# A change to a kernel

A Trainium2 kernel in raw Bass. Each change is traced through the code before it is run; then its result is given, and at the end why.

## The inputs

From the reference program:

~~~python
D_MODEL = 2048
BATCH = 1
SEQ = 256
DEPTH = 1
CHUNK = 64
EPS = 1e-6
S5_GROUPS = 32
S5_GROUP_DIM = 16
S5_WIDTH = S5_GROUPS * S5_GROUP_DIM
S5_STATE = 64
S5_DT_MIN = 1e-3
S5_DT_MAX = 1e-1
HG_HEADS = 6
HG_DK = 128
HG_DV = 128
HG_KEY_WIDTH = HG_HEADS * HG_DK
HG_WIDTH = HG_HEADS * HG_DV
ML_HEADS = 4
ML_DH = 192
ML_WIDTH = ML_HEADS * ML_DH
ML_CONV = 4
MIX_WIDTH = S5_WIDTH + HG_WIDTH + ML_WIDTH
N_BRANCH = 3
FFN_DIM = 5632
FFN_CONV = 3
IN_WIDTHS = (S5_WIDTH,
             HG_KEY_WIDTH, HG_KEY_WIDTH,
             HG_WIDTH, HG_WIDTH,
             ML_WIDTH, ML_WIDTH, ML_WIDTH,
             ML_HEADS, ML_HEADS,
             N_BRANCH * D_MODEL)
IN_TOTAL = 12040
_first_inputs = first_inputs
_narrow_inputs = first_inputs
Q_BLOCK = 128
D_PLE = 256
POOL_WIDTH = D_MODEL // 2
POOL_WINDOWS = (2, 4, 8, 16)
POOL_GROUPS = len(POOL_WINDOWS)
POOL_GROUP_WIDTH = POOL_WIDTH // POOL_GROUPS
V_HEAD = 128
MLA_HEADS = (D_MODEL // 2) // V_HEAD
QK_NOPE = 128
def setup_inputs(seed=0):
    out = dict(first_inputs(seed))
    for name, value in second_inputs(seed + 1).items():
        if name != "x":
            out[name + "_2"] = value
    return out
def setup_inputs(seed=0):
    import zlib
    import numpy as np
    out = dict(_drawn_inputs(seed))
    spreads = {}
    factors = {'mix_norm_gain_2': 8.0,
     'pool_scale_2': 7.062,
     'q_lat_gain_2': 8.0,
     'kv_lat_gain_2': 8.0,
     'w_uq_2': 4.839,
     'w_ukv_2': 3.541,
     'q_norm_gain_2': 8.0,
     'k_norm_gain_2': 8.0,
     'ffn_norm_gain_2': 8.0,
     'expert_u_2': 2.759,
     'ple_norm_gain_2': 64.0,
     'p_2': 3.546,
     'w_ple_gate_2': 5.296,
     'w_ple_proj_2': 3.546}
    for name, (base, spread) in spreads.items():
        noise = np.random.default_rng([zlib.crc32(name.encode()), seed]).standard_normal(out[name].shape)
        drawn = base * np.exp(spread * noise) if base else spread * noise
        out[name] = __import__('jax').numpy.asarray(drawn.astype(out[name].dtype))
    for name, factor in factors.items():
        out[name] = (out[name] * factor).astype(out[name].dtype)
    return out
~~~

## The kernel

This version passes the check below. Parts that the changes do not touch are left out, as marked.

~~~python
from contextlib import ExitStack
import numpy as np
import concourse.bass as bass
from concourse import mybir
F32 = mybir.dt.float32
F32R = mybir.dt.float32r
I32 = mybir.dt.int32
U32 = mybir.dt.uint32
ALU = mybir.AluOpType
ACT = mybir.ActivationFunctionType
AX = mybir.AxisListType
P = 128
T = 256
D = 2048
KD = D // P
# ... lines 16 to 21 left out
MH, MD = 4, 192
FT = 44
# ... lines 24 to 26 left out
NK = 128
# ... lines 28 to 35 left out
PANELS = {}
# ... lines 37 to 42 left out
    PANELS[_name] = _n
# ... lines 44 to 61 left out
def is_split(n):
    return any(split and first <= n < end for first, end, split in RUNS)
# ... lines 64 to 91 left out
OUT = {}
# ... lines 93 to 95 left out
    OUT[_name] = _n
# ... lines 97 to 104 left out
class Count:
    def __init__(self, eng, sem):
        self.eng, self.sem, self.base, self.i, self.per, self.k = eng, sem, 0, None, 0, 0
    def value(self):
        return self.base + self.k if self.i is None else self.i * self.per + (self.base + self.k)
    def mark(self, ins):
        ins.then_inc(self.sem, 1)
        self.k += 1
    def link(self, ins):
        self.mark(ins)
        self.eng.wait_ge(self.sem, self.value())
    def enter(self, i, per):
        self.base, self.k, self.i, self.per = self.base + self.k, 0, i, per
    def leave(self, times):
        assert self.k == self.per, (self.k, self.per)
        self.base, self.k, self.i = self.base + times * self.per, 0, None
def two_blocks_kernel(nc, xT, stream, params, consts, mixc, pT, pos, outT):
    ctx = ExitStack()
    with ctx:
        def sem(name):
            return ctx.enter_context(nc.semaphore(name))
        def sb(name, shape, dt=F32):
            return ctx.enter_context(nc.sbuf_tensor(name, shape, dt))
# ... lines 128 to 136 left out
            pass
        whi, wlo = (sb(name, [P, D], F32R) for name in ("whi", "wlo"))
# ... lines 139 to 151 stand in the diff
            return arena1[0:parts, at:at + n]
        def area2(at, n, parts=P):
            assert at + n <= ARENA2, (at, n)
            return arena2[0:parts, at:at + n]
        def area3(at, n, parts=P):
            assert at + n <= ARENA2 + KD * T, (at, n)
            return arena3[0:parts, at:at + n]
# ... lines 159 to 168 left out
        z2, y2 = area2(0, 17 * T), area2(W1 - 4096, KD * T)
        def z2t(k, n=1):
            return z2[:, k * T:(k + n) * T]
# ... lines 172 to 178 left out
        ZU, ZQ, ZF, ZI, ZG, ZC, ZV, ZO, ZIF, ZGA, ZGB = 0, 4, 10, 16, 22, 28, 34, 40, 46, 47, 63
# ... lines 180 to 198 left out
        men = area(W1 + 5384, T)
        mden = area(W1 + 5640, T)
# ... lines 201 to 207 stand in the diff
        posi = area2(at2 + 14336 + 5 * T, T, 64).bitcast(I32)
        pb = [qn, kn, qrope]
# ... lines 210 to 214 left out
        A = area3(0, NK * T)
        q2 = area3(0, 16 * T)
# ... lines 217 to 227 left out
        etm = area3(SCR + 13312, 3 * T)
        gsum = area3(SCR + 14080, 16)
# ... lines 230 to 239 stand in the diff
        w_hi = sem("w_hi")
        w_lo_pool, w_lo_dve = sem("w_lo_pool"), sem("w_lo_dve")
        quarter_used = sem("quarter_used")
        x_hi = sem("x_hi")
        x_lo_pool, x_lo_dve = sem("x_lo_pool"), sem("x_lo_dve")
        tile_hi, tile_lo = sem("tile_hi"), sem("tile_lo")
        res_parked, res_back = sem("res_parked"), sem("res_back")
        panel_done = sem("panel_done")
        evac_done = sem("evac_done")
# ... lines 249 to 251 left out
        S = {k: sem(k) for k in (
# ... lines 253 to 255 left out
            "hg_sc", "hg_masked", "hg_vt", "hg_vtc", "hg_o", "hg_oc", "hg_sq", "hg_ss", "hg_ms", "hg_rt",
# ... lines 257 to 263 stand in the diff
            "pp_out", "pp_ev", "out_ready")}
        def quarters(a, g):
            return a[:, g * QUARTER:(g + 1) * QUARTER]
        def turn(i, per, v):
            return v if i is None else i * per + v
        def wait_landed(eng, n, half, i=None, per=0):
            eng.wait_ge(landed[2 * (n % SLOTS) + half], turn(i, 16 * per // SLOTS, 16 * (n // SLOTS + 1)))
        def high_parts(act, n, i=None, per=0):
            s, before = split_index(n), split_before(n)
            for g in range(4):
                if g % 2 == 0:
                    wait_landed(act, n, g // 2, i, per)
                if before is not None and g < 3:
                    act.wait_ge(quarter_used, turn(i, 3 * per, 3 * (s - 1) + g + 1))
                elif before is not None:
                    act.wait_ge(panel_done, turn(i, per, before + 1))
                act.activation(quarters(whi, g), quarters(ring[:, n % SLOTS, :], g), ACT.Copy).then_inc(w_hi, 1)
        def rests(eng, n, i=None, per=0):
            first, done = (0, w_lo_pool) if eng is nc.gpsimd else (1, w_lo_dve)
            for g in (first, first + 2):
                eng.wait_ge(w_hi, turn(i, 4 * per, 4 * split_index(n) + g + 1))
                eng.tensor_tensor(quarters(wlo, g), quarters(ring[:, n % SLOTS, :], g), quarters(whi, g).bitcast(F32),
                                  ALU.subtract).then_inc(done, 1)
        def rests_loop(eng, n, count):
            turns = count // 4 if count >= 8 else 0
            if turns:
                with eng.Fori(0, turns) as i:
                    for j in range(4):
                        rests(eng, n + j, i, 4)
            for j in range(4 * turns, count):
# ... lines 294 to 304 stand in the diff
        def _(sp):
            def fill(n, half=None, i=None):
# ... lines 307 to 310 left out
            def refill(n, split, i=None):
                if not split:
                    sp.wait_ge(panel_done, turn(i, 2, n - 1))
# ... lines 314 to 326 left out
            for first, end, split in RUNS:
                first, end = first + SLOTS, min(end + SLOTS, NPANELS)
                turns = (end - first) // 2 if end - first >= 4 else 0
# ... lines 330 to 335 left out
            for q in range(4):
                sp.wait_ge(S["out_ready"], 4 * q + 4)
                sp.dma_start(outT[:, q * 4 * T:(q + 1) * 4 * T], res[:, q * 4 * T:(q + 1) * 4 * T]).then_inc(out_st, 16)
            sp.wait_ge(out_st, 64)
            sp.wait_ge(res_parked, 16)
        @block.tensor
        def _(pe):
            def arrive(n, i=None, per=0):
                for half in range(2):
                    wait_landed(pe, n, half, i, per)
            def slot(n, k, m=P, rows=slice(0, P)):
                return ring[rows, n % SLOTS, k * P:k * P + m]
            def project(n, p, src, i=None, pern=0, perp=0, norm=None):
                arrive(n, i, pern)
                if i is not None:
                    pe.wait_ge(evac_done, i * perp + (p - 3))
                elif p >= 4:
                    pe.wait_ge(evac_done, p - 3)
# ... lines 354 to 357 left out
                                   start=(k == 0), stop=(k == KD - 1))
# ... lines 359 to 369 stand in the diff
                    quarter_ready(n, g, i, 4)
# ... lines 371 to 378 stand in the diff
                    project_split(n, p, name)
                done = 1 if name else 0
                turns = (count - done) // 4
# ... lines 382 to 386 left out
            def project_loop(n, p, count, src, first=None):
                done = 4 if p == 0 else 0
                turns = (count - done) // 4
# ... lines 390 to 398 left out
            def square_quarter(r, sq, tiles, q, bank=4, i=None):
                pe.wait_ge(rms_sq, turn(i, 1, 4 * r + q + 1))
# ... lines 401 to 420 left out
            def accumulate_all(n, count, tiles_before):
                def one(k, i=None, first=False, end=False):
                    pe.wait_ge(tile_lo, turn(i, 4, tiles_before + k + 1))
# ... lines 424 to 430 stand in the diff
                turns = (count - 2) // 4
                with pe.Fori(0, turns) as i:
# ... lines 433 to 440 left out
            pe.wait_ge(panel_done, PANELS["s5"])
            pe.sem_inc(panel_done, 1)
            def s5_inputs(g):
                pe.wait_ge(evac_done, g + 1)
# ... lines 445 to 500 left out
            def hg_output(h):
# ... lines 502 to 504 left out
                pe.matmul(ps[:, 5, P:T], hvt[:, 0:P], hms[:, T:T + P], start=False, stop=True,
                          skip_group_check=True).then_inc(S["hg_o"], 1)
# ... lines 507 to 516 left out
            for h in range(HG):
                mm = pe.matmul(ps[:, 4 + h // 2, (h % 2) * T:(h % 2 + 1) * T], ones, zt(ZF + h), start=True, stop=True,
                               skip_group_check=True)
# ... lines 520 to 523 left out
            for c in range(2 * MH):
                h, half = c % MH, c // MH
# ... lines 526 to 694 left out
            def at_scores(h):
# ... lines 696 to 700 left out
                for b in range(2):
                    out = bank[:, b * P:b * P + P + b * P]
                    pe.matmul(out, q[:, b * P:(b + 1) * P], k[:, 0:P + b * P], start=True, stop=False, skip_group_check=True)
                    mm = pe.matmul(out, qq[0:64, b * P:(b + 1) * P], kk[0:64, 0:P + b * P], start=False, stop=True,
                                   skip_group_check=True)
                mm.then_inc(S["at_s"], 1)
            def at_values(h):
# ... lines 708 to 718 left out
                pe.matmul(ps[:, 7, P:T], vtm[:, 1024 + h * P:1024 + (h + 1) * P], pt[u][:, T:3 * P], start=False, stop=True,
                          skip_group_check=True).then_inc(S["at_o"], 1)
# ... lines 721 to 783 left out
        def _(dve):
            step = Count(dve, dve_step)
            evac = Count(dve, evac_done)
            L = step.link
            N = {}
            def tell(name, ins):
                if name not in N:
                    N[name] = Count(dve, S[name])
                N[name].link(ins)
            def tt(out, a, b, op):
                return dve.tensor_tensor(out, a, b, op)
            def ts(out, a, s1, s2, op0, op1=None):
                return dve.tensor_scalar(out, a, s1, s2, op0) if op1 is None else dve.tensor_scalar(out, a, s1, s2, op0, op1)
            def stt(out, a, s, b, op0, op1):
                return dve.scalar_tensor_tensor(out, a, s, b, op0, op1)
            rms_c = {k: Count(dve, s) for k, s in (("ms", rms_ms), ("out", rms_out))}
            def normalise(r, src, dst, gain, tiles, bank=4):
# ... lines 801 to 804 left out
                for k in range(tiles):
                    c = slice(k * T, (k + 1) * T)
                    last = stt(dst[:, c], src[:, c], pc(gain, k), rstd[:], ALU.mult, ALU.mult)
# ... lines 808 to 817 left out
            def add_residual(p, count):
                for j in range(4):
# ... lines 820 to 834 stand in the diff
            dve.wait_ge(x_in, 16)
# ... lines 836 to 858 left out
            for half in range(2):
                wait_landed(dve, n, half)
# ... lines 861 to 966 left out
            for k in range(6):
# ... lines 968 to 970 left out
                for d in range(1, 4):
                    last = stt(w[:, d:T], x[:, 0:T - d], pc("conv_w", (3 - d) * 6 + k), w[:, d:T], ALU.mult, ALU.add)
# ... lines 973 to 1023 left out
            def merge(m, i=None):
                v = (lambda c, per: c if i is None else i * per + c)
                gate = (lambda k: zt(k + m) if i is None else z[:, bass.ds(i * (4 * T) + (k + m) * T, T)])
                out = merged[:, m * T:(m + 1) * T] if i is None else merged[:, bass.ds(i * (4 * T) + m * T, T)]
                a, b = ps[:, 4 + 2 * (m % 2), 0:T], ps[:, 4 + 2 * (m % 2), T:2 * T]
                dve.wait_ge(panel_done, v(PANELS["merge"] + 2 * m + 2, 8))
                L(tt(mg[0], a, gate(ZGA), ALU.mult))
                L(tt(mg[1], b, gate(ZGB), ALU.mult))
                dve.wait_ge(evac_done, v(OUT["gc"] + m + 1, 4))
# ... lines 1033 to 1048 left out
            dve.wait_ge(evac_done, OUT["wout"])
            evac.base = OUT["wout"]
            add_residual(OUT["wout"], KD)
# ... lines 1052 to 1076 stand in the diff
                for b in range(8):
                    c = slice(b * BANK, (b + 1) * BANK)
                    tell("res_done", tt(res[:, c], src[:, c], ps[:, b, :], ALU.add))
            tile_c = Count(dve, tile_lo)
            def tile_rest(k, src, before, i=None):
                dve.wait_ge(tile_hi, turn(i, 4, before + k + 1))
                c = src[:, k * T:(k + 1) * T] if i is None else src[:, bass.ds(i * (4 * T) + k * T, T)]
                tile_c.mark(tt(tlo[k % 2], c, thi[k % 2].bitcast(F32), ALU.subtract))
            def accumulation_rests(n, count, src, before):
                tile_rest(0, src, before)
                turns = (count - 1) // 4
# ... lines 1088 to 1098 left out
            add_all(PANELS["down"] + FT, res)
            normalise(2, res, res, "final", KD, 0)
# ... lines 1101 to 1108 stand in the diff
                s3 = src[:, a * T:8 * T].rearrange("p (c t) -> p c t", t=T)
# ... lines 1110 to 1126 stand in the diff
                else:
                    dve.wait_ge(panel_done, PANELS["pool"] + 1)
# ... lines 1129 to 1131 left out
            ang, turns, cos, sin, kro = rope
# ... lines 1133 to 1141 left out
            for o in range(16):
                dve.wait_ge(S["at_q"], o + 1)
                bank = ps[:, 4 + o % 4, 0:T]
# ... lines 1145 to 1193 left out
            dve.wait_ge(evac_done, OUT["wout2"])
            evac.base, evac.k = OUT["wout2"], 0
            add_residual(OUT["wout2"], KD)
# ... lines 1197 to 1216 stand in the diff
                    top16(val[:, 16 * k:16 * k + 16], vidx[:, 16 * k:16 * k + 16], s12[:, k * NK:(k + 1) * NK])
                v4 = val[:, 256 * b:256 * b + 256].rearrange("p (h s k) -> p h s k", s=2, k=16)
                cb4 = cand[:, 2048 * b:2048 * b + 2048].rearrange("p (h i j) -> p h i j", i=16, j=16)
                L(tt(cb4, v4[:, :, 0, :].unsqueeze(3).to_broadcast([P, PH, 16, 16]),
# ... lines 1221 to 1229 stand in the diff
            L(dve.tensor_copy(gsum.unsqueeze(2), top))
            tell("pk_g", tt(c3, c3, gsum.unsqueeze(2).to_broadcast([P, 16, 16]), ALU.subtract))
# ... lines 1232 to 1235 left out
            L(dve.tensor_copy(vidf, vidx))
            e3 = eqt.rearrange("p (a j) -> p a j", j=16)
# ... lines 1238 to 1244 stand in the diff
                    i4 = vidf[:, 256 * b:256 * b + 256].rearrange("p (h s k) -> p h s k", s=2, k=16)[:, :, half, :]
                    L(tt(e4, e4, i4.unsqueeze(2).to_broadcast([P, PH, 16, 16]), ALU.mult))
                    L(dve.tensor_reduce(etm[:, half * T + b * P:half * T + (b + 1) * P], e3, AX.X, ALU.add))
            dve.wait_ge(S["pk_e"], 1)
            L(dve.tensor_reduce(gsum, c3, AX.X, ALU.add))
# ... lines 1250 to 1262 stand in the diff
                if g:
                    dve.wait_ge(S["tok_mm"], 4 * g if i is None else i * 16 + 4 * g)
                for t in range(4 * g, 4 * g + 4):
                    e = (lambda k: et[:, k * T + t:k * T + t + 1] if i is None else et[:, bass.ds(i * 16 + (k * T + t), 1)])
                    N["oh1_done"].mark(ts(oh1[:, t % 4 * P:(t % 4 + 1) * P], iota, e(0), e(2), ALU.is_equal, ALU.mult))
# ... lines 1268 to 1274 stand in the diff
                weigh(g)
            with dve.Fori(0, T // 16 - 1) as i:
# ... lines 1277 to 1288 left out
            def projected(half):
                dve.wait_ge(panel_done, PANELS["pp"] + half + 1)
                for b in range(4 * half, 4 * half + 4):
                    tell("pp_ev", dve.tensor_copy(ppj[:, b * BANK:(b + 1) * BANK], ps[:, b, :]))
            projected(0)
            normalise(7, res, nx(), "ple", KD)
            x_rest(dve, "ple", nx(), 1)
            rests(dve, PANELS["pg"])
            dve.wait_ge(panel_done, PANELS["pg"])
# ... lines 1298 to 1319 stand in the diff
            evac = Count(act, evac_done)
            sq_c, rt_c = Count(act, rms_sq), Count(act, rms_rt)
            N = {}
            def tell(name, ins):
                if name not in N:
                    N[name] = Count(act, S[name])
                N[name].link(ins)
            def fn(out, x, f, **kw):
                return act.activation(out, x, f, **kw)
# ... lines 1329 to 1337 left out
            def high_and_squares(n, p):
                with act.Fori(0, 4) as i:
# ... lines 1340 to 1342 left out
                    act.wait_ge(evac_done, i * 4 + (p + 4))
                    c = bass.ds(i * (4 * T), 4 * T)
                    sq_c.link(fn(nx()[:, c], res[:, c], ACT.Square))
                    sq_c.leave(4)
            def x_high_norm(r, name):
                for q in range(4):
                    act.wait_ge(rms_out, 4 * r + q + 1)
                    x_high(act, name, q, nx())
            def accumulation_high(n, count, src, before):
                def tile(k, i=None):
                    act.wait_ge(panel_done, turn(i, 4, n + k - 1))
                    c = src[:, k * T:(k + 1) * T] if i is None else src[:, bass.ds(i * (4 * T) + k * T, T)]
                    fn(thi[k % 2], c, ACT.Copy).then_inc(tile_hi, 1)
                tile(0)
                turns = (count - 1) // 4
                with act.Fori(0, turns) as i:
                    for k in range(1, 5):
                        tile(k, i)
                        high_parts(act, n + k, i, 4)
# ... lines 1362 to 1381 stand in the diff
            act.wait_ge(par_in, 16)
# ... lines 1383 to 1399 left out
            for m in range(4):
                if m < 3:
                    act.wait_ge(S["s5_glu"], m + 1)
                else:
                    act.wait_ge(panel_done, PANELS["glu"] + 1)
# ... lines 1405 to 1441 left out
            for c in range(2 * MH):
                h, half = c % MH, c // MH
                act.wait_ge(S["ml_qk"], c + 1)
                for mi, (tile, r0, rows, _) in enumerate(head_parts(h)):
                    x = ps[r0:r0 + rows, 4 + c % 4, mi * T:(mi + 1) * T]
                    dst = (mca[:, tile * T:(tile + 1) * T] if half else zt(ZC + tile))[r0:r0 + rows, :]
# ... lines 1448 to 1475 left out
            def gate(m, i=None):
                act.wait_ge(panel_done, PANELS["merge"] + 2 * m + 1 if i is None else i * 8 + (PANELS["merge"] + 2 * m + 1))
                if m >= 2:
                    act.wait_ge(S["branch_read"], m - 1 if i is None else i * 4 + (m - 1))
                evac.link(fn(mg[3 + m % 2], ps[:, (OUT["gc"] + m) % 4, 0:T], ACT.Sigmoid))
# ... lines 1481 to 1489 left out
            act.wait_ge(panel_done, PANELS["merge"] + 31)
# ... lines 1491 to 1497 left out
            with act.Fori(0, FT // 2) as i:
                N["ff_silu"].enter(i, 2)
# ... lines 1500 to 1506 stand in the diff
            accumulation_high(PANELS["down"], FT, gff, 0)
            high_parts(act, PANELS["in2"])
            squares(res, nx(), KD, lambda q: act.wait_ge(S["res_done"], 2 * q + 2))
            root(2)
# ... lines 1511 to 1518 stand in the diff
            ang, _, cos, sin, _ = rope
# ... lines 1520 to 1524 left out
            def take(o):
                act.wait_ge(S["at_q"], o + 1)
                bank = ps[:, 4 + o % 4, :]
# ... lines 1528 to 1566 left out
            x_high(act, "y", 3, y2)
# ... lines 1568 to 1575 stand in the diff
                    act.wait_ge(S["pk_s"], g + 1)
                else:
                    act.wait_ge(panel_done, PANELS["subk"] + 1)
# ... lines 1579 to 1590 stand in the diff
            experts(24, 40)
            act.wait_ge(S["pk_tc"], 1)
            experts(64, 64)
            N["oh2_act"], N["oh2_sq"] = Count(act, S["oh2_act"]), Count(act, S["oh2_sq"])
            def two(g, i=None):
                for t in range(2):
                    c = T + 4 * g + 2 + t
                    e = et[:, c:c + 1] if i is None else et[:, bass.ds(i * 8 + c, 1)]
                    ins = fn(osq[:, t * P:(t + 1) * P], iota, ACT.Square, bias=e, scale=-1.0)
                    N["oh2_sq"].mark(ins) if t == 0 else N["oh2_sq"].link(ins)
                if g >= 2:
                    act.wait_ge(S["tok_mm"], turn(i, 8, 4 * g - 4))
# ... lines 1603 to 1615 left out
            squares(res, nx(), KD, lambda q: act.wait_ge(S["res_done"], 2 * q + 10))
# ... lines 1617 to 1636 stand in the diff
        def _(pool):
# ... lines 1638 to 1659 left out
            pool.dma_start(outT, res[:]).then_inc(res_parked, 16)
            rests_loop(pool, PANELS["pq"] + 1, KD - 1)
            rests_loop(pool, PANELS["eu"], NK + 1)
            pool.wait_ge(panel_done, PANELS["ev"])
            pool.wait_ge(res_parked, 16)
# ... lines 1665 to 1697 left out
def _pack(blocks):
# ... lines 1699 to 1701 left out
    for i in range(n):
        part = a[:, i * D:(i + 1) * D]
# ... lines 1704 to 1743 left out
        for half in range(2):
# ... lines 1745 to 1778 left out
    for name, src in (("mix", "mix_norm"), ("ffn", "ffn_norm"), ("final", "final_norm"), ("mix2", "mix_norm_gain_2"),
                      ("ffn2", "ffn_norm_gain_2"), ("ple", "ple_norm_gain_2"), ("s5_d", "s5_d"), ("b_glu", "s5_b_glu"),
                      ("hg_lb", "hg_lower_bounds"), ("hg_norm", "hg_norm"), ("conv_b", "ml_conv_b"), ("ml_norm", "ml_norm"),
                      ("pool_scale", "pool_scale_2"), ("q_lat", "q_lat_gain_2"), ("kv_lat", "kv_lat_gain_2")):
# ... lines 1783 to 1792 left out
    for name, src in (("qn", "q_norm_gain_2"), ("kn", "k_norm_gain_2")):
# ... lines 1794 to 1835 left out
~~~

## The check

Each version is built for the chip and then run in the instruction-level simulator with its race detector on. The run must end, and the outputs must be finite and agree with the reference within bounds. A version can fail by a data race, a semaphore race, a deadlock, NaN or inf, wrong values, a read of memory that it has not written, or a refusal by the build. The simulator fills memory that was never written with NaN and refuses most reads of bytes that still belong to an earlier tile. The race detector takes semaphore waits and drains, with what follows from them, as order. Queue order serves between TensorE's matmuls and transposes, except in the row-tile case below; on another engine it does not order a compute instruction's write after an earlier compute instruction's read, whatever the distance. It also counts as data races, when nothing orders them, two engines on one PSUM bank and 32-partition quadrant, reads included; two matmuls from different row tiles of one tiling mode into one bank and quadrant; and two Pool instructions in which different Q7 cores both read or both write the same 16 partitions, the cores being counted from each operand's start partition. A wait on an engine's compute instruction covers its earlier compute instructions. Most reads of SBUF or PSUM bytes last written under another tensor's name are refused, padding included.

## Change 1, to the kernel above

~~~diff
--- before.py
+++ after.py
@@ -139,13 +139,13 @@
         with nc.sbuf_tensor("parked", [P, 8192], F32) as parked:
             res2 = parked[:, 2 * T:2 * T + KD * T]
             pTs = parked[:, 28 * T:30 * T]
-        xhi, xlo = (sb(name, [P, KD * T], F32R) for name in ("xhi", "xlo"))
+        xhl = sb("xhl", [P, KD, 2, T], F32R)
         with nc.sbuf_tensor("arena3", [P, ARENA2 + KD * T], F32) as arena3:
             pass
         arena2 = sb("arena2", [P, ARENA2])
         res = sb("res", [P, KD * T])
-        thi = [xhi[:, k * T:(k + 1) * T] for k in range(2)]
-        tlo = [xlo[:, (14 + k) * T:(15 + k) * T] for k in range(2)]
+        pair = [xhl[:, k, :, :] for k in (0, KD - 1)]
+        thi, tlo = ([a[:, part, :] for a in pair] for part in range(2))
         ps = ctx.enter_context(nc.psum_tensor("ps", [P, 8, BANK], F32))
         def area(at, n, parts=P):
             assert at + n <= ARENA1, (at, n)
@@ -201,7 +201,7 @@
         merged = area(24 * T, KD * T)
         mg = [area(W1 + k * T, T) for k in range(6)]
         gff = area2(0, FT * T)
-        fa, fb = area2(FT * T, T), area2(FT * T + T, T)
+        fa, fb, fx = (area2((FT + k) * T, T) for k in range(3))
         at2 = 17 * T
         qn, kn, qrope, krope, rq, sq, vtm = (area2(at2 + k * 2048, 2048) for k in range(7))
         rope = [area2(at2 + 14336 + k * T, T, 64) for k in range(5)]
@@ -230,10 +230,12 @@
         TAIL = NK * T
         et = area3(TAIL, 3 * T)
         oh1 = area3(TAIL + 768, 4 * P)
+        ex = [area3(TAIL + 768 + k * T, T) for k in range(2)]
         oh2 = area3(TAIL + 1280, 8 * P)
         osq = area3(TAIL + 2304, 2 * P)
         ppj = area3(0, KD * T)
         gt = area3(4096, 4 * T)
+        gx = [area3(4096 + (4 + k) * T, T) for k in range(2)]
         x_in, par_in, con_in, mix_in, pos_in, p_in, out_st = (sem(s) for s in (
             "x_in", "par_in", "con_in", "mix_in", "pos_in", "p_in", "out_st"))
         landed = [sem(f"landed{s}") for s in range(2 * SLOTS)]
@@ -257,7 +259,7 @@
             "yb_done", "ml_conv", "ml_ca", "ml_qk", "ml_qkc", "ml_ax", "ml_e", "ml_e1", "ml_ln", "ml_rows",
             "ml_at", "ml_atc", "ml_vt", "ml_vtc", "ml_bc", "ml_x", "ml_w", "ml_sc", "ml_p", "ml_nd", "ml_h",
             "ml_sq", "ml_ss", "ml_ms", "ml_rt", "ml_og", "yc_done", "sig_ab", "branch_read", "merged_done",
-            "ff_silu", "ff_out", "res_done",
+            "ff_silu", "ff_out", "ff_conv", "res_done", "ex_act", "gate_act",
             "po_d", "po_y", "po_yc", "rp_angle", "rp_sin", "at_q", "at_qc", "at_sq", "at_ss", "at_ms", "at_rt",
             "at_qn", "at_rot", "at_rotc", "at_done", "at_s", "at_mx", "at_e", "at_p", "at_t", "at_tc", "at_o", "at_oc",
             "pk_s", "pk_sc", "pk_g", "pk_e", "pk_et", "pk_t", "pk_tc", "oh1_done", "oh2_done", "oh2_turn", "oh2_act", "oh2_sq", "tok_mm", "tok_ev",
@@ -294,11 +296,13 @@
                 rests(eng, n + j)
         def x_high(act, name, q, src, i=None):
             c = slice(4 * q * T, 4 * (q + 1) * T) if i is None else bass.ds(i * (4 * T), 4 * T)
-            act.activation(xhi[:, c], src[:, c], ACT.Copy).then_inc(x_hi, 1)
+            k = slice(4 * q, 4 * (q + 1)) if i is None else bass.ds(i * 4, 4)
+            act.activation(xhl[:, k, 0, :], src[:, c].rearrange("p (k t) -> p k t", t=T), ACT.Copy).then_inc(x_hi, 1)
         def x_rest(eng, name, src, q):
-            c = slice(4 * q * T, 4 * (q + 1) * T)
+            k = slice(4 * q, 4 * (q + 1))
+            x = src[:, 4 * q * T:4 * (q + 1) * T].rearrange("p (k t) -> p k t", t=T)
             eng.wait_ge(x_hi, XQ[name] + q + 1)
-            eng.tensor_tensor(xlo[:, c], src[:, c], xhi[:, c].bitcast(F32), ALU.subtract) \
+            eng.tensor_tensor(xhl[:, k, 1, :], x, xhl[:, k, 0, :].bitcast(F32), ALU.subtract) \
                 .then_inc(x_lo_dve if q % 2 else x_lo_pool, 1)
         block = ctx.enter_context(nc.Block())
         @block.sync
@@ -359,11 +363,17 @@
                 mm.then_inc(panel_done, 1)
             def quarter_ready(n, g, i=None, per=0):
                 pe.wait_ge((w_lo_pool, w_lo_dve)[g % 2], turn(i, 2 * per, 2 * split_index(n) + g // 2 + 1))
-            def products(out, k, hi, lo, start, stop, **kw):
+            def products(out, k, hl, start, stop, **kw):
                 b = slice(k * P, (k + 1) * P)
-                pe.matmul(out, whi[:, b], hi, start=start, stop=False, **kw)
-                pe.matmul(out, whi[:, b], lo, start=False, stop=False, **kw)
-                return pe.matmul(out, wlo[:, b], hi, start=False, stop=stop, **kw)
+                pe.matmul(out, whi[:, b], hl[:, 0, :], start=start, stop=False, **kw)
+                pe.matmul(out, whi[:, b], hl[:, 1, :], start=False, stop=False, **kw)
+                return pe.matmul(out, wlo[:, b], hl[:, 0, :], start=False, stop=stop, **kw)
+            def wide_products(bank, k):
+                b = slice(k * P, (k + 1) * P)
+                pe.matmul(ps[:, bank, :], whi[:, b], xhl[:, k, :, :].rearrange("p a t -> p (a t)"), start=(k == 0), stop=False,
+                          skip_group_check=True)
+                return pe.matmul(ps[:, bank, T:2 * T], wlo[:, b], xhl[:, k, 0, :], start=False, stop=(k == KD - 1),
+                                 skip_group_check=True)
             def project_split(n, p, name, i=None):
                 pe.wait_ge(evac_done, turn(i, 4, p - 3))
                 for g in range(4):
@@ -371,8 +381,7 @@
                     if name:
                         pe.wait_ge((x_lo_pool, x_lo_dve)[g % 2], XQ[name] // 2 + g // 2 + 1)
                     for k in range(4 * g, 4 * g + 4):
-                        t = slice(k * T, (k + 1) * T)
-                        mm = products(ps[:, p % 4, 0:T], k, xhi[:, t], xlo[:, t], k == 0, k == KD - 1)
+                        mm = wide_products(p % 4, k)
                     mm.then_inc(quarter_used if g < 3 else panel_done, 1)
             def split_loop(n, p, count, name=None):
                 if name:
@@ -424,7 +433,7 @@
                     for g in range(4):
                         quarter_ready(n + k, g, i, 4)
                         for m in range(4 * g, 4 * g + 4):
-                            mm = products(ps[:, m // 2, (m % 2) * T:(m % 2 + 1) * T], m, thi[k % 2], tlo[k % 2],
+                            mm = products(ps[:, m // 2, (m % 2) * T:(m % 2 + 1) * T], m, pair[k % 2],
                                           first and m % 2 == 0, end, skip_group_check=True)
                         mm.then_inc(quarter_used if g < 3 else panel_done, 1)
                 one(0, first=True)
@@ -820,15 +829,36 @@
                     evac_add(p + j, j)
                 with dve.Fori(0, count // 4 - 1) as i:
                     evac.enter(i, 4)
+                    step.enter(i, 4)
                     for j in range(4, 8):
                         evac_add(p + j, j, i)
                     evac.leave(count // 4 - 1)
+                    step.leave(count // 4 - 1)
             def evac_add(p, j, i=None):
                 n = panel_of(p)
                 rests(dve, n + 1, i, 4)
                 dve.wait_ge(panel_done, turn(i, 4, n + 1))
                 c = res[:, j * T:(j + 1) * T] if i is None else res[:, bass.ds(i * (4 * T) + j * T, T)]
-                evac.link(tt(c, c, ps[:, p % 4, 0:T], ALU.add))
+                L(tt(c, c, ps[:, p % 4, 0:T], ALU.add))
+                evac.link(tt(c, c, ps[:, p % 4, T:2 * T], ALU.add))
+            def join(out, p):
+                evac.link(dve.tensor_reduce(out, ps[:, p % 4, :].rearrange("p (a t) -> p t a", a=2), AX.X, ALU.add))
+            def rests_and_outputs(n, p, count, dst, after):
+                turns = (count - 1) // 4
+                with dve.Fori(0, turns) as i:
+                    evac.enter(i, 4)
+                    for j in range(4):
+                        rests(dve, n + j + 1, i, 4)
+                        dve.wait_ge(panel_done, turn(i, 4, n + j + 1))
+                        join(dst[:, bass.ds(i * (4 * T) + j * T, T)], p + j)
+                    evac.leave(turns)
+                for j in range(4 * turns, count):
+                    if j < count - 1:
+                        rests(dve, n + j + 1)
+                    else:
+                        rests(dve, after)
+                    dve.wait_ge(panel_done, n + j + 1)
+                    join(dst[:, j * T:(j + 1) * T], p + j)
             def panel_of(p):
                 return p - OUT["wout"] + PANELS["wout"] if p < OUT["up"] else p - OUT["wout2"] + PANELS["wout2"]
             dve.wait_ge(par_in, 16)
@@ -1052,25 +1082,29 @@
             normalise(1, res, nx(), "ffn", KD)
             for q in (1, 3):
                 x_rest(dve, "ffn", nx(), q)
-            N["ff_out"] = Count(dve, S["ff_out"])
+            N["ff_out"], N["ff_conv"] = Count(dve, S["ff_out"]), Count(dve, S["ff_conv"])
             def ffn_pair(u, i):
                 for half, f in ((0, fa), (1, fb)):
                     p = OUT["up"] + 2 * u + half
                     rests(dve, PANELS["up"] + 2 * u + half + 1, i, 4)
                     w = (lambda c: par[:, bass.ds(i * 16 + (COL["fconv"] + 8 * u + 4 * half + c), 1)])
-                    x = ps[:, p % 4, 0:T]
                     dve.wait_ge(panel_done, i * 4 + (PANELS["up"] + 2 * u + half + 1))
-                    L(ts(f, x, w(2), w(3), ALU.mult, ALU.add))
-                    L(stt(f[:, 1:T], x[:, 0:T - 1], w(1), f[:, 1:T], ALU.mult, ALU.add))
-                    evac.link(stt(f[:, 2:T], x[:, 0:T - 2], w(0), f[:, 2:T], ALU.mult, ALU.add))
+                    join(fx, p)
+                    L(ts(f, fx, w(2), w(3), ALU.mult, ALU.add))
+                    L(stt(f[:, 1:T], fx[:, 0:T - 1], w(1), f[:, 1:T], ALU.mult, ALU.add))
+                    last = stt(f[:, 2:T], fx[:, 0:T - 2], w(0), f[:, 2:T], ALU.mult, ALU.add)
+                    if half == 0:
+                        tell("ff_conv", last)
+                    else:
+                        L(last)
                 dve.wait_ge(S["ff_silu"], i * 2 + (u + 1))
                 tell("ff_out", tt(gff[:, bass.ds(i * (2 * T) + u * T, T)], fa, fb, ALU.mult))
             with dve.Fori(0, FT // 2) as i:
-                for c, per in ((step, 8), (evac, 4), (N["ff_out"], 2)):
+                for c, per in ((step, 10), (evac, 4), (N["ff_out"], 2), (N["ff_conv"], 2)):
                     c.enter(i, per)
                 for u in range(2):
                     ffn_pair(u, i)
-                for c in (step, evac, N["ff_out"]):
+                for c in (step, evac, N["ff_out"], N["ff_conv"]):
                     c.leave(FT // 2)
             def add_all(n, src):
                 dve.wait_ge(panel_done, n)
@@ -1101,8 +1135,14 @@
             normalise(3, res, nx(), "mix2", KD)
             for q in (1, 3):
                 x_rest(dve, "mix2", nx(), q)
-            rests_loop(dve, PANELS["in2"] + 1, 8)
-            dve.wait_ge(evac_done, OUT["in2"] + 8)
+            evac.base, evac.k = OUT["in2"], 0
+            def project2(j):
+                if j < 16:
+                    rests(dve, PANELS["in2"] + j + 1)
+                dve.wait_ge(panel_done, PANELS["in2"] + j + 1)
+                join(z2t(j), OUT["in2"] + j)
+            for j in range(8):
+                project2(j)
             src = z2
             for k in range(4):
                 dst, d, a = pb[k % 2], 1 << k, 2 * k
@@ -1110,17 +1150,18 @@
                 d3 = dst[:, a * T:8 * T].rearrange("p (c t) -> p c t", t=T)
                 L(tt(d3[:, :, d:T], s3[:, :, d:T], s3[:, :, 0:T - d], ALU.add))
                 L(dve.tensor_copy(d3[:, :, 0:d], s3[:, :, 0:d]))
-                rests(dve, PANELS["in2"] + 9 + 2 * k)
+                project2(8 + 2 * k)
                 c = slice(a * T, (a + 2) * T)
                 cnt = mc("invcnt", T, k * T).unsqueeze(1).to_broadcast([P, 2, T])
                 L(tt(pb[2][:, c].rearrange("p (c t) -> p c t", t=T), dst[:, c].rearrange("p (c t) -> p c t", t=T), cnt, ALU.mult))
-                rests(dve, PANELS["in2"] + 10 + 2 * k)
+                project2(9 + 2 * k)
                 last = tt(pb[2][:, c], pb[2][:, c], z2[:, c], ALU.subtract)
                 if k < 3:
                     L(last)
                 else:
                     tell("po_d", last)
                 src = dst
+            project2(16)
             for c in range(8):
                 if c < 7:
                     dve.wait_ge(S["po_y"], c + 1)
@@ -1197,20 +1238,37 @@
             normalise(6, res, nx(), "ffn2", KD)
             for q in (1, 3):
                 x_rest(dve, "ffn2", nx(), q)
-            rests_loop(dve, PANELS["pq"] + 1, 16 - 1)
-            rests(dve, PANELS["eu"])
+            evac.base, evac.k = OUT["pq"], 0
+            rests_and_outputs(PANELS["pq"], OUT["pq"], 16, q2, PANELS["eu"])
+            def expert(e, i=None):
+                rests(dve, PANELS["eu"] + e + 1, i, 4)
+                if e:
+                    joined(e - 1, i)
+            def joined(e, i=None):
+                dve.wait_ge(panel_done, turn(i, 4, PANELS["eu"] + e + 1))
+                if e >= 2:
+                    dve.wait_ge(S["ex_act"], turn(i, 4, e - 1))
+                join(ex[e % 2], OUT["eu"] + e)
+            def expert_loop(e, count):
+                with dve.Fori(0, count // 4) as i:
+                    evac.enter(i, 4)
+                    for j in range(4):
+                        expert(e + j, i)
+                    evac.leave(count // 4)
+                for j in range(count // 4 * 4, count):
+                    expert(e + j)
             def top16(vals, idx, src):
                 L(dve.max(vals[:, 0:8], src))
                 L(dve.max_index(idx[:, 0:8], vals[:, 0:8], src))
                 L(dve.match_replace(src, vals[:, 0:8], src, -3e38))
                 L(dve.max(vals[:, 8:16], src))
                 L(dve.max_index(idx[:, 8:16], vals[:, 8:16], src))
-            eu = PANELS["eu"] + 1
+            eu = 0
             for b in range(2):
                 for c in range(16):
                     k = 16 * b + c
                     if c % 2:
-                        rests(dve, eu)
+                        expert(eu)
                         eu += 1
                     if c % 4 == 0:
                         dve.wait_ge(S["pk_sc"], 4 * b + c // 4 + 1)
@@ -1221,9 +1279,8 @@
                      v4[:, :, 1, :].unsqueeze(2).to_broadcast([P, PH, 16, 16]), ALU.add))
                 for h in range(PH):
                     k = PH * b + h
-                    if h % 2:
-                        rests(dve, eu)
-                        eu += 1
+                    expert(eu)
+                    eu += 1
                     top16(cval[:, 16 * k:16 * k + 16], cidx[:, 16 * k:16 * k + 16], cand[:, 256 * k:256 * k + 256])
             c3 = cval.rearrange("p (h k) -> p h k", k=16)
             top = cval.rearrange("p (h k) -> p h k", k=16)[:, :, 0:1]
@@ -1238,7 +1295,7 @@
             e4 = eqt.rearrange("p (h k j) -> p h k j", k=16, j=16)
             for half in range(2):
                 for b in range(2):
-                    rests(dve, eu)
+                    expert(eu)
                     eu += 1
                     L(tt(e3, cdf[half][:, P * b:P * b + P].unsqueeze(2).to_broadcast([P, P, 16]),
                          iota[:, 0:16].unsqueeze(1).to_broadcast([P, P, 16]), ALU.is_equal))
@@ -1250,13 +1307,14 @@
             L(dve.reciprocal(gsum, gsum))
             tell("pk_et", tt(etm[:, 2 * T:3 * T].rearrange("p (h k) -> p h k", k=16), c3,
                              gsum.unsqueeze(2).to_broadcast([P, 16, 16]), ALU.mult))
-            rests_loop(dve, eu, PANELS["eu"] + NK // 2 + 1 - eu)
+            expert_loop(eu, NK // 2 - eu)
             dve.wait_ge(S["pk_t"], 1)
             dve.wait_ge(res_parked, 16)
             for k in range(2):
                 L(dve.tensor_copy(et[:, k * T:(k + 1) * T], ps[:, 4 + k, 0:T]))
             tell("pk_tc", dve.tensor_copy(et[:, 2 * T:3 * T], ps[:, 6, 0:T]))
-            rests_loop(dve, PANELS["eu"] + NK // 2 + 1, NK // 2)
+            expert_loop(NK // 2, NK // 2)
+            joined(NK - 1)
             N["oh1_done"], N["tok_ev"] = Count(dve, S["oh1_done"]), Count(dve, S["tok_ev"])
             a3 = A.rearrange("p (e t) -> p t e", t=T)
             def rows(g, i=None):
@@ -1268,7 +1326,7 @@
             def weigh(g, i=None):
                 c = a3[:, 4 * g:4 * g + 4, :] if i is None else a3[:, bass.ds(i * 16 + 4 * g, 4), :]
                 N["tok_ev"].mark(tt(c, c, ps[:, 4 + g % 4, :].rearrange("p (t e) -> p t e", e=P), ALU.mult))
-            dve.wait_ge(evac_done, OUT["pg"])
+            dve.wait_ge(S["ex_act"], NK)
             rows(0)
             for g in range(3):
                 rows(g + 1)
@@ -1298,22 +1356,35 @@
             x_rest(dve, "ple", nx(), 3)
             projected(1)
             N["out_ready"] = Count(dve, S["out_ready"])
-            def finish(j, i=None):
+            evac.base, evac.k = OUT["pg"], 0
+            def gate(j, i=None):
                 if j < KD - 1:
                     rests(dve, PANELS["pg"] + j + 1, i, 4)
-                dve.wait_ge(evac_done, turn(i, 4, OUT["pg"] + j + 1))
+                dve.wait_ge(panel_done, turn(i, 4, PANELS["pg"] + j + 1))
+                if j >= 2:
+                    dve.wait_ge(S["gate_act"], turn(i, 4, j - 1))
+                join(gx[j % 2], OUT["pg"] + j)
+            def finish(j, i=None):
+                dve.wait_ge(S["gate_act"], turn(i, 4, j + 1))
                 c, r = (a[:, j * T:(j + 1) * T] if i is None else a[:, bass.ds(i * (4 * T) + j * T, T)] for a in (ppj, res))
                 L(tt(c, c, gt[:, j % 4 * T:(j % 4 + 1) * T], ALU.mult))
                 tell("out_ready", tt(r, r, c, ALU.add))
-            with dve.Fori(0, KD // 4 - 1) as i:
-                step.enter(i, 4)
-                N["out_ready"].enter(i, 4)
-                for j in range(4):
-                    finish(j, i)
-                step.leave(KD // 4 - 1)
-                N["out_ready"].leave(KD // 4 - 1)
+            gate(0)
+            for j in range(1, 4):
+                gate(j)
+                finish(j - 1)
+            with dve.Fori(0, KD // 4 - 2) as i:
+                for c in (step, evac, N["out_ready"]):
+                    c.enter(i, 4)
+                for j in range(4, 8):
+                    gate(j, i)
+                    finish(j - 1, i)
+                for c in (step, evac, N["out_ready"]):
+                    c.leave(KD // 4 - 2)
             for j in range(KD - 4, KD):
-                finish(j)
+                gate(j)
+                finish(j - 1)
+            finish(KD - 1)
         @block.scalar
         def _(act):
             step = Count(act, act_step)
@@ -1362,20 +1433,22 @@
                 for k in range(1 + 4 * turns, count):
                     tile(k)
                     high_parts(act, n + k)
+            def high_loop(n, count):
+                with act.Fori(0, count // 4) as i:
+                    for j in range(4):
+                        high_parts(act, n + j, i, 4)
+                for j in range(count // 4 * 4, count):
+                    high_parts(act, n + j)
             def read_outputs(n, p, count, dst, at):
-                turns = 0 if count < 8 else (count - 1) // 4 if is_split(n) else count // 4
+                turns = 0 if count < 8 else count // 4
                 if turns:
                     with act.Fori(0, turns) as i:
                         evac.enter(i, 4)
                         for j in range(4):
-                            if is_split(n):
-                                high_parts(act, n + j + 1, i, 4)
                             act.wait_ge(panel_done, i * 4 + (n + j + 1))
                             evac.link(fn(dst[:, bass.ds(i * (4 * T) + (at + j) * T, T)], ps[:, (p + j) % 4, 0:T], ACT.Copy))
                         evac.leave(turns)
                 for j in range(4 * turns, count):
-                    if is_split(n) and j < count - 1:
-                        high_parts(act, n + j + 1)
                     act.wait_ge(panel_done, n + j + 1)
                     evac.link(fn(dst[:, (at + j) * T:(at + j + 1) * T], ps[:, (p + j) % 4, 0:T], ACT.Copy))
             s = [s5s[:, 16 * k:16 * k + 16] for k in range(5)]
@@ -1500,7 +1573,7 @@
                 for u in range(2):
                     high_parts(act, PANELS["up"] + 2 * u + 1, i, 4)
                     high_parts(act, PANELS["up"] + 2 * u + 2, i, 4)
-                    act.wait_ge(evac_done, i * 4 + (OUT["up"] + 2 * u + 1))
+                    act.wait_ge(S["ff_conv"], i * 2 + (u + 1))
                     tell("ff_silu", fn(fa, fa, ACT.Silu))
                 N["ff_silu"].leave(FT // 2)
             act.wait_ge(S["ff_out"], FT)
@@ -1511,8 +1584,8 @@
             squares(res, nx(), KD, lambda q: act.wait_ge(rms_out, 9 + q))
             root(3)
             x_high_norm(3, "mix2")
-            evac.base, evac.k = OUT["in2"], 0
-            read_outputs(PANELS["in2"], OUT["in2"], 17, z2, 0)
+            high_loop(PANELS["in2"] + 1, 16)
+            act.wait_ge(evac_done, OUT["in2"] + 17)
             for r in range(2):
                 squares(z2t(8 + 4 * r, 4), sq[:, 4 * r * T:(4 * r + 4) * T], 4)
                 root(4 + r)
@@ -1568,8 +1641,7 @@
             high_and_squares(PANELS["wout2"] + 1, OUT["wout2"])
             root(6)
             x_high_norm(6, "ffn2")
-            evac.base, evac.k = OUT["pq"], 0
-            read_outputs(PANELS["pq"], OUT["pq"], 16, q2, 0)
+            high_loop(PANELS["pq"] + 1, KD - 1)
             high_parts(act, PANELS["eu"])
             for g in range(8):
                 if g < 7:
@@ -1579,12 +1651,13 @@
                 tell("pk_sc", fn(s12[:, g * BANK:(g + 1) * BANK], ps[:, 4 + g % 4, :], ACT.Copy))
             def experts(e, count):
                 with act.Fori(0, count // 4) as i:
-                    evac.enter(i, 4)
+                    N["ex_act"].enter(i, 4)
                     for j in range(4):
                         high_parts(act, PANELS["eu"] + e + j + 1, i, 4)
-                        act.wait_ge(panel_done, i * 4 + (PANELS["eu"] + e + j + 1))
-                        evac.link(fn(A[:, bass.ds(i * (4 * T) + (e + j) * T, T)], ps[:, j, 0:T], ACT.Gelu_apprx_tanh))
-                    evac.leave(count // 4)
+                        act.wait_ge(evac_done, i * 4 + (OUT["eu"] + e + j + 1))
+                        tell("ex_act", fn(A[:, bass.ds(i * (4 * T) + (e + j) * T, T)], ex[j % 2], ACT.Gelu_apprx_tanh))
+                    N["ex_act"].leave(count // 4)
+            N["ex_act"] = Count(act, S["ex_act"])
             experts(0, 24)
             act.wait_ge(S["pk_g"], 1)
             tell("pk_e", fn(cval, cval, ACT.Exp))
@@ -1617,20 +1690,21 @@
             root(7)
             x_high_norm(7, "ple")
             high_parts(act, PANELS["pg"])
+            N["gate_act"] = Count(act, S["gate_act"])
             def embed(m, i=None):
                 if m < KD - 1:
                     high_parts(act, PANELS["pg"] + m + 1, i, 4)
-                act.wait_ge(panel_done, turn(i, 4, PANELS["pg"] + m + 1))
+                act.wait_ge(evac_done, turn(i, 4, OUT["pg"] + m + 1))
                 if m >= 4:
                     act.wait_ge(S["out_ready"], turn(i, 4, m - 3))
-                evac.link(fn(gt[:, m % 4 * T:(m % 4 + 1) * T], ps[:, m % 4, 0:T], ACT.Sigmoid))
+                tell("gate_act", fn(gt[:, m % 4 * T:(m % 4 + 1) * T], gx[m % 2], ACT.Sigmoid))
             for m in range(4):
                 embed(m)
             with act.Fori(0, 2) as i:
-                evac.enter(i, 4)
+                N["gate_act"].enter(i, 4)
                 for m in range(4, 8):
                     embed(m, i)
-                evac.leave(2)
+                N["gate_act"].leave(2)
             for m in range(KD - 4, KD):
                 embed(m)
         @block.gpsimd
~~~

### Trace

**Step 1. The hunks in order.**
- `xhi`/`xlo` become `xhl` [P,16,2,256]; `thi`/`tlo` become slices of tiles 0 and 15.
- `fx` is added in area2; `ex` and `gx` in area3; semaphores `ff_conv`, `ex_act`, `gate_act`.
- `x_high`/`x_rest` write `xhl` with 3-D patterns.
- `wide_products`: one 512-column matmul plus a 256-column one into bank p%4. The accumulation loop takes `pair`.
- DVE: `evac_add` adds both bank halves; `join` reduces them; `rests_and_outputs` is new.
- `ffn_pair` joins into `fx`; step goes from 8 to 10.
- in2: `project2` on DVE. pq: `rests_and_outputs`. eu: `expert`, `joined`, `expert_loop`.
- pg: `gate` and `finish` on DVE.
- ACT: `high_loop` replaces reads; silu waits on `ff_conv`; `experts` and `embed` wait on `evac_done` and tell `ex_act`/`gate_act`.

**Step 2. Does the tile layout still fit over `parked`?** `xhl` has 16·2·256 = 8192 floats, the size of `parked`. `res2` is floats 512..4607, `pTs` 7168..7679. Old `thi` was 0..511 and `tlo` 7680..8191. New `pair[0]` is 0..511 and `pair[1]` 7680..8191. The accumulation tiles cover the same union and miss both parked ranges. The full-width `x_high` at q=3 is another matter: it writes the high halves of tiles 12..15, and tile 14 is exactly 7168..7679, with its high half on `pTs`. Step 9 returns to that.

**Step 3. Is the wide matmul legal, and does it sum correctly?** The output is 512 fp32, one 2 KiB bank, and the moving operand is 512 wide, both within the Trainium skill's limits (PSUM, rule 1). At k=0 `start=True` covers the whole bank, so all bits are set. The second matmul then adds into 256..511 with start=False. Low half = whi·hi, high half = whi·lo + wlo·hi; their sum is the old three products. TensorE writes land in issue order.

**Step 4. `evac_add` counters.** The first four trips add four to `step` and four to `evac`. In the loop each trip has four `L` and four `evac.link`, and both enter with 4 and leave with count//4−1 = 3. The second add reads `c` after the wait of `L`. ACT's `high_and_squares` waits on `evac_done`, raised only by the second add. This agrees.

**Step 5. `ffn_pair`.** Per u: half 0 gives two `L` and one `ff_conv`, half 1 gives three `L`. Two u give step 10, ff_conv 2, evac 4, ff_out 2, matching the constants. Every read of `fx` is waited on before the next `join(fx, p)`. ACT waits `i * 2 + (u + 1)` on `ff_conv`, which follows the last write of `fa`. Is there a cycle? ACT issues high parts for 2u+1 and 2u+2 before that wait; DVE needs w_hi for 2u+1 (half 0) and 2u+2 (half 1). Both are already issued, so it runs.
`fx` ends at 47·256 = 12032, below the 20224 that `posi` already reaches in area2.

**Step 6. in2 and pq.** `project2(j)` calls `rests` for panel in2+j+1, then waits for panel_done in2+j+1. ACT's `high_loop(PANELS["in2"] + 1, 16)` supplies w_hi without waiting on `evac_done`, and reads outputs only after OUT+17. The calls are 8, then 8 to 15 in pairs, then 16: 17 joins. For pq, turns=(16−1)//4=3 covers 0..11, then 12..15 with `after` = eu for the last. ACT issues pq+1..pq+15, then `high_parts(act, PANELS["eu"])`, again without an evac wait. Neither forms a cycle.

**Step 7. The eu phase, by hand.** `evac` stands at OUT["pq"]+16, the count before eu's first output. DVE reaches c=1 of b=0: `expert(0)` runs `rests(dve, PANELS["eu"] + e + 1, i, 4)`, for panel eu+1, and no join because of `if e:`. ACT in `experts(0, 24)`, i=0, j=0: `high_parts(act, PANELS["eu"] + e + j + 1, i, 4)` issues eu+1, so that `rests` can finish. ACT then executes `act.wait_ge(evac_done, i * 4 + (OUT["eu"] + e + j + 1))`, for OUT["eu"]+1.

Who raises `evac_done` to OUT["eu"]+1? Only `joined(0)`, called by `expert(1)` at c=3. But `expert(1)` runs `rests` for panel eu+2 first. With s = split_index(eu+1), DVE's first wait there is `eng.wait_ge(w_hi, ... 4 * split_index(n) + g + 1)` with g=1: 4(s+1)+2 = 4s+6. `w_hi` is raised only by `high_parts`, four per panel, and after eu+1 it stands at 4s+4. The parts for eu+2 are issued by ACT at j=1, behind its wait on OUT["eu"]+1.

So DVE waits for ACT's w_hi, and ACT waits for DVE's evac_done. Could another engine break the ring? The Pool's `rests_loop` waits on w_hi and raises `w_lo_pool` only. PE raises panel_done, which neither blocked wait names. The ring is closed on every schedule.

**Step 8. Did the old code have that ring?** Old ACT waited on `panel_done` for panel eu+e+j+1, which needs the low parts of panel eu+e, not those of the next panel; DVE's `rests` needed only high parts. ACT could always proceed. The change puts DVE's join of output e behind the rests of panel eu+e+2, one panel ahead of what ACT has issued.
A second imbalance stands behind it: DVE now calls 8+8 experts per b, 32 before `pk_g`, whereas ACT issues high parts only to eu+24 before `act.wait_ge(S["pk_g"], 1)`. `expert(24)` would stall there as well.

**Step 9. Later places, briefly.** The pg phase: `gate(j)` does rests of pg+j+1 and then joins j; ACT issues pg+m+1 before waiting for join m, so no ring. The `pTs` overlap: `x_high_norm(7, "ple")` waits only on `rms_out`, while DVE delays its own `x_rest(dve, "ple", nx(), 3)` until panel_done pg. The ACT write to tile 14 has no such wait printed, so a race with PE's second pp panel is likely. The PE lines there are left out. This comes after the eu phase in any case.

**Step 10. Weighing.** The race over `pTs` lies beyond a point the run should never reach. The ring between `w_hi` and `evac_done` at `expert(1)` is certain and comes first; the earlier phases traced close. The forecast is a deadlock early in the eu panels.

Verdict before the run: it deadlocks (chance of passing: 3 in 100).

### Result

The version deadlocked.

~~~text
DeadlockException: Deadlock detected!
simulate(): machine quiescent with 46 timeline(s) still parked — deadlock:
  core 0 I-13901: parked on SemWait { wait: SyncWait { sync_type: semaphore, id: 111, ant_name: Some("w_hi"), wait_mode: sem_ge_reg, wait_value: None, wait_reg: Some("Pool_tmp_13898") }, receive_overhead_ns: 35 }
  core 0 I-14290: parked on SemWait { wait: SyncWait { sync_type: semaphore, id: 123, ant_name: Some("evac_done"), wait_mode: sem_ge_reg, wait_value: None, wait_reg: Some("Activation_tmp_12713") }, receive_overhead_ns: 4 }
  core 0 I-258: parked on SemWait { wait: SyncWait { sync_type: semaphore, id: 112, ant_name: Some("w_lo_pool"), wait_mode: sem_ge_reg, wait_value: None, wait_reg: Some("SP_tmp_255") }, receive_overhead_ns: 0 }
  core 0 I-5620: parked on SemWait { wait: SyncWait { sync_type: semaphore, id: 112, ant_name: Some("w_lo_pool"), wait_mode: sem_ge_reg, wait_value: None, wait_reg: Some("PE_tmp_5617") }, receive_overhead_ns: 29 }
[cut]
~~~

## Trying a fix

Step 7's ring: Activation parked on `evac_done`, Pool on `w_hi`; the DVE line is cut. `expert` must join before its rests. Step 8's `pk_g` count and Step 9's `pTs` write are mended too, and `ex`, likely inside `res`, needs `res_parked` before its first write.

~~~diff
--- before.py
+++ after.py
@@ -1242,7 +1242,7 @@
             rests_and_outputs(PANELS["pq"], OUT["pq"], 16, q2, PANELS["eu"])
             def expert(e, i=None):
-                rests(dve, PANELS["eu"] + e + 1, i, 4)
                 if e:
                     joined(e - 1, i)
+                rests(dve, PANELS["eu"] + e + 1, i, 4)
             def joined(e, i=None):
                 dve.wait_ge(panel_done, turn(i, 4, PANELS["eu"] + e + 1))
@@ -1264,4 +1264,5 @@
                 L(dve.max(vals[:, 8:16], src))
                 L(dve.max_index(idx[:, 8:16], vals[:, 8:16], src))
+            dve.wait_ge(res_parked, 16)
             eu = 0
             for b in range(2):
@@ -1419,4 +1420,6 @@
                 for q in range(4):
                     act.wait_ge(rms_out, 4 * r + q + 1)
+                    if name == "ple" and q == 3:
+                        act.wait_ge(panel_done, PANELS["pg"])
                     x_high(act, name, q, nx())
             def accumulation_high(n, count, src, before):
@@ -1659,8 +1662,8 @@
                     N["ex_act"].leave(count // 4)
             N["ex_act"] = Count(act, S["ex_act"])
-            experts(0, 24)
+            experts(0, 32)
             act.wait_ge(S["pk_g"], 1)
             tell("pk_e", fn(cval, cval, ACT.Exp))
-            experts(24, 40)
+            experts(32, 32)
             act.wait_ge(S["pk_tc"], 1)
             experts(64, 64)
~~~

Join e-1 now needs only panels whose parts are out, and it frees ACT to issue the parts that `expert(e)` splits. With 32 outputs before `pk_g`, join 31 falls in `expert(32)`, after `pk_g` is told, so no ring remains. The new waits name the parking DMA and the pp panels, neither of which needs anything that the waiting engine issues after its wait. The risk is in left-out lines: the scratch layout above `A`, and uses of `fx` and `gx` space. Chance of passing: 77 in 100.

The patched version passed the check.

The patched version ends and passes, so it no longer has the ring; it was not run on a chip. By the code, the swap in `expert` removes the ring of Step 7, and `experts(0, 32)` removes the stall behind it. No hunk was tested alone. The printed messages give no wait values, so that the parked waits belong to the first eu panels follows from the code. The early `res_parked` wait rests on the left-out value of `ARENA2` and may add order that is not needed.

## Why change 1 failed

The rule comes from the code: `w_hi` rises only in `high_parts`, which ACT issues in order, and `evac_done` for the eu outputs now rises only in the DVE's `join`. Each join must therefore need no parts that ACT issues after its wait for that join. Before the change ACT itself raised `evac_done` after a wait on `panel_done`, which needed the DVE's rests only of panels whose high parts ACT had already issued.

A chip would hang too, since these are plain semaphore waits that nothing else can meet.

The trace in hindsight. The forecast of the trace was right, and Step 7 decided it; its count holds. Its "the count before eu's first output" rests on left-out values of OUT. Step 8's second stall, `expert(24)` needing eu+25 while ACT has issued eu+24, holds by the code but was not run by itself; `experts(0, 32)` removes it. Step 9's race on `pTs` rests partly on left-out PE lines and was not reached in the failing run. The patched version orders that write by a wait on `panel_done` for pg before the q=3 `x_high` of "ple".

To carry over. When an evacuation moves to another engine and its consumer now waits for that engine, list for each trip which panel's parts each engine must have issued before its wait. A mover that waits, before its move, for parts that the consumer issues only after its wait for that move closes a ring.
